# A change to a kernel

A Trainium2 kernel in Tile for eight cores. Each change is traced through the code before it is run; then its result is given, and at the end why.

## The inputs

From the reference program:

~~~python
D_MODEL = 1024
BATCH = 1
SEQ = 512
DEPTH = 2
DEC_BATCH = 1
DEC_SEQ = 512
PAST_LEN = 128
N_META = 16
GRID_W = 64
Q_BLOCK = 128
RMS_EPS = 1e-6
ROPE_THETA = 10000.0
MLA_HEADS = 4
MLA_Q_RANK = 384
MLA_KV_RANK = 256
MLA_NOPE = 128
MLA_ROPE = 64
MLA_V = 128
MLA_QK = MLA_NOPE + MLA_ROPE
CONV_DIM = D_MODEL // 2
CONV_WIDTH = 3
IN0_SPLITS = (MLA_Q_RANK, MLA_KV_RANK, MLA_ROPE, CONV_DIM, CONV_DIM, CONV_DIM)
IN0_DIM = MLA_Q_RANK + MLA_KV_RANK + MLA_ROPE + 3 * CONV_DIM
MIX0_DIM = MLA_HEADS * MLA_V + CONV_DIM
GQA_Q_HEADS = 8
GQA_KV_HEADS = 2
GQA_GROUP = GQA_Q_HEADS // GQA_KV_HEADS
GQA_HEAD_DIM = 128
AXIAL_DIM = GQA_HEAD_DIM // 2
IN1_DIM = (GQA_Q_HEADS + 2 * GQA_KV_HEADS) * GQA_HEAD_DIM
MIX1_DIM = GQA_Q_HEADS * GQA_HEAD_DIM
FFN_HIDDEN = ((8 * D_MODEL + 3 * 256 - 1) // (3 * 256)) * 256
N_EVEN = (DEPTH + 1) // 2
N_ODD = DEPTH // 2
kernel_name = 'hybrid_mla_conv_gqa_axial_encoder'
_drawn_inputs = setup_float32
def setup_float32(seed: int = 0) -> dict:
    key = jax.random.key(0)
    ks = jax.random.split(key, 22)
    def dense(k, shape, fan_in):
        return jax.random.normal(k, shape, jnp.float32) * fan_in ** -0.5
    def gain(k, shape):
        return 1.0 + 0.02 * jax.random.normal(k, shape, jnp.float32)
    return {
        'x_prompt': jax.random.normal(ks[0], (BATCH, SEQ, D_MODEL), jnp.float32),
        'x_sample': jax.random.normal(ks[1], (DEC_BATCH, DEC_SEQ, D_MODEL), jnp.float32),
        'meta_tokens': jax.random.normal(ks[2], (N_META, D_MODEL), jnp.float32),
        'mix_norm_g': gain(ks[3], (DEPTH, D_MODEL)),
        'ffn_norm_g': gain(ks[4], (DEPTH, D_MODEL)),
        'mla_w_in': dense(ks[5], (N_EVEN, D_MODEL, IN0_DIM), D_MODEL),
        'mla_q_a_g': gain(ks[6], (N_EVEN, MLA_Q_RANK)),
        'mla_kv_a_g': gain(ks[7], (N_EVEN, MLA_KV_RANK)),
        'mla_w_uq': dense(ks[8], (N_EVEN, MLA_Q_RANK, MLA_HEADS * MLA_QK), MLA_Q_RANK),
        'mla_w_ukv': dense(ks[9], (N_EVEN, MLA_KV_RANK, MLA_HEADS * (MLA_NOPE + MLA_V)), MLA_KV_RANK),
        'mla_q_g': gain(ks[10], (N_EVEN, MLA_QK)),
        'mla_k_g': gain(ks[11], (N_EVEN, MLA_QK)),
        'conv_w': dense(ks[12], (N_EVEN, CONV_WIDTH, CONV_DIM), CONV_WIDTH),
        'even_w_out': dense(ks[13], (N_EVEN, MIX0_DIM, D_MODEL), MIX0_DIM),
        'gqa_w_qkv': dense(ks[14], (N_ODD, D_MODEL, IN1_DIM), D_MODEL),
        'gqa_q_g': gain(ks[15], (N_ODD, GQA_HEAD_DIM)),
        'gqa_k_g': gain(ks[16], (N_ODD, GQA_HEAD_DIM)),
        'odd_w_out': dense(ks[17], (N_ODD, MIX1_DIM, D_MODEL), MIX1_DIM),
        'ffn_w1': dense(ks[18], (DEPTH, D_MODEL, FFN_HIDDEN), D_MODEL),
        'ffn_w3': dense(ks[19], (DEPTH, D_MODEL, FFN_HIDDEN), D_MODEL),
        'ffn_w2': dense(ks[20], (DEPTH, FFN_HIDDEN, D_MODEL), FFN_HIDDEN),
    }
def setup_float32(seed=0):
    import zlib
    import numpy as np
    out = dict(_drawn_inputs(seed))
    spreads = {}
    factors = {'ffn_norm_g': 3.177,
     'mla_q_a_g': 8.0,
     'mla_kv_a_g': 8.0,
     'mla_q_g': 8.0,
     'mla_k_g': 8.0,
     'gqa_q_g': 24.251,
     'gqa_k_g': 23.796}
    for name, (base, spread) in spreads.items():
        noise = np.random.default_rng([zlib.crc32(name.encode()), seed]).standard_normal(out[name].shape)
        drawn = base * np.exp(spread * noise) if base else spread * noise
        out[name] = jnp.asarray(drawn.astype(out[name].dtype))
    for name, factor in factors.items():
        out[name] = (out[name] * factor).astype(out[name].dtype)
    return out
def setup_inputs():
    return {k: jnp.asarray(v).astype(jnp.bfloat16) for k, v in setup_float32(0).items()}
~~~

## The kernel

This version passes the check below. Parts that the changes do not touch are left out, as marked.

~~~python
import numpy as np
import ml_dtypes
from concourse import mybir, bass
from concourse.libnrt import PhysicalAddress, get_dma_mask_from_physical, logical_to_physical_core_id
BF = mybir.dt.bfloat16
F16 = mybir.dt.float16
F32 = mybir.dt.float32
ACT = mybir.ActivationFunctionType
ALU = mybir.AluOpType
AX = mybir.AxisListType
POOL = mybir.EngineType.Pool
EPS = 1e-6
SQ = 0.25
NW = 9
GROUP = [list(range(8))]
ALL = ("core_a", "core_b", "hbm")
def input_shard_spec():
    return {
        "x_prompt": (None, ALL, None),
        "x_sample": (None, ALL, None),
        "meta_tokens": (ALL, None),
        "ffn_w1": (None, None, "hbm"),
        "ffn_w3": (None, None, "hbm"),
        "ffn_w2": (None, "hbm", None),
    }
def _tables():
    def freqs(dim):
        return (np.float32(10000.0) ** (-np.arange(0, dim, 2, dtype=np.float32) / np.float32(dim))).astype(np.float32)
# ... lines 29 to 33 left out
    for c in range(8):
        pos = np.concatenate([16 + 64 * c + np.arange(64), 2 * c + np.arange(2)]).astype(np.float32)
        a0 = fr[:, None] * pos[None, :]
# ... lines 37 to 42 left out
        out[c, :, 3] = np.sin(a1) * sign[:, None]
    return out.reshape(8, 128, 4 * 66)
def _consts():
    ident = np.eye(128, dtype=np.float32)
    perm = np.zeros((128, 128), np.float32)
    for i in range(128):
        perm[(i // 64) * 64 + (i % 64 + 32) % 64, i] = 1.0
    return np.concatenate([ident, perm], axis=1)
def pair_send(tc, cc, out_ap, in_ap, sem):
    n = 0
    for arm in tc.SwitchCoreId([POOL], n=128):
        ph = logical_to_physical_core_id(arm.logical ^ 1, 0, trn_type="TRN2")
        pa = PhysicalAddress.from_phys(ph)
        mask = get_dma_mask_from_physical(arm.pa.phys, ph)
        n = bin(mask).count("1")
        cc.remote_dma(out_ap, in_ap, remote_sem=sem, pid=pa.pnc, routing_id=pa.rid, dma_engine_mask=mask)
    return n
def kernel(tc, ins, outs):
    nc = tc.nc
    nc.scalar.preload_act_table_set("natural_log_exp_and_others")
    with (
        tc.sbuf_pool(name="one", bufs=1) as one,
        tc.sbuf_pool(name="wp", bufs=1) as wp,
        tc.sbuf_pool(name="tmp", bufs=2) as tmp,
        tc.psum_pool(name="ps", bufs=1) as ps,
    ):
        Kernel(tc, nc, ins, outs, one, wp, tmp, ps).run()
class Kernel:
    def __init__(self, tc, nc, ins, outs, one, wp, tmp, ps):
        self.tc, self.nc, self.ins, self.outs = tc, nc, ins, outs
        self.one, self.wp, self.tmp, self.ps = one, wp, tmp, ps
        self.wdma = []
        self.flip = 0
    def T(self, name, shape, dt, tag=None, bufs=1):
        return self.one.tile(shape, dt, name=name, tag=tag or name, bufs=bufs)
    def B(self, shape, dt, name):
        return self.tmp.tile(shape, dt, name=name, tag="big", bufs=8)
    def S2(self, dt=F32):
        return self.ps.tile([128, 2, 512 if dt == F32 else 1024], dt, name="pS", tag="S", bufs=2)
    def M(self, dt=F32):
        return self.ps.tile([128, 512 if dt == F32 else 1024], dt, name="pM", tag="M", bufs=4)
    def paced(self, ins):
        self.wdma.append(ins)
        if len(self.wdma) > 3:
            self.tc.add_manual_dep(
                ins.ins, self.wdma[-4].ins.name,
                mybir.DependencyInfo(mybir.DependencyClass.Sync, mybir.DependencyReason.DATA), reason="pace",
            )
    def wload(self, name, src, k, width, tag="wc", parts=4):
        bufs = NW if tag == "wc" else 1
        t = self.wp.tile([128, k, width], BF, name=name, tag=tag, bufs=bufs)
        step = (k + parts - 1) // parts
        for a in range(0, k, step):
            b = min(k, a + step)
            self.paced(self.nc.sync.dma_start(out=t[:, a:b, :], in_=src[:, a:b, :]))
        return t
    def wcols(self, name, w2d, c0, c1, **kw):
        v = w2d.rearrange("(k p) n -> p k n", p=128)
        return self.wload(name, v[:, :, c0:c1], w2d.shape[0] // 128, c1 - c0, **kw)
    def load_ffn13(self, l):
        w1, w3 = self.ins["ffn_w1"][l], self.ins["ffn_w3"][l]
        self.w1, self.w3 = [], []
        for i, (a, b) in enumerate([(0, 512), (512, 1024), (1024, 1408)]):
            self.w1.append(self.wcols(f"w1_{l}_{i}", w1, a, b))
            self.w3.append(self.wcols(f"w3_{l}_{i}", w3, a, b))
    def load_ffn2(self, l):
        v = self.ins["ffn_w2"][l].rearrange("(k p) n -> p k n", p=128)
        self.w2 = [self.wload(f"w2_{l}_{i}", v[:, a:b, :], b - a, 1024) for i, (a, b) in enumerate([(0, 4), (4, 8), (8, 11)])]
    def rstd(self, out, ss, n, eps=EPS, mul=1.0):
        self.nc.scalar.activation(out, ss, ACT.Ln, bias=eps / mul ** 2, scale=1.0 / n / mul ** 2)
        self.nc.scalar.activation(out, out, ACT.Exp, scale=-0.5)
    def mm(self, out, lhsT, rhs, start, stop):
        self.nc.tensor.matmul(out, lhsT, rhs, start=bool(start), stop=bool(stop))
    def warm(self, n):
        p = self.M()
        for _ in range(n):
            self.mm(p[:], self.ident, self.fill[:], True, True)
    def run(self):
        nc, tc, ins = self.nc, self.tc, self.ins
        T, B, S2, M, mm = self.T, self.B, self.S2, self.M, self.mm
        V, A, G = nc.vector, nc.scalar, nc.gpsimd
        xs = [T(f"x{s}", [66, 1024], BF, f"al{s}") for s in range(2)]
        ident_b = T("identb", [128, 128], BF)
        c16 = T("c16", [128, 256], F16)
        cb = nc.inline_tensor(np.eye(128, dtype=np.float32).astype(ml_dtypes.bfloat16), name="cident")
        cf = nc.inline_tensor(_consts().astype(np.float16), name="cperm")
        ct = nc.inline_tensor(_tables(), name="ctab")
        rows0, rowsA, rowsB = T("rows0", [16, 128], BF), T("rowsA", [9, 128], BF), T("rowsB", [30, 128], BF)
        nc.sync.dma_start(out=xs[0][0:64, :], in_=ins["x_prompt"][0])
        nc.scalar.dma_start(out=ident_b[:], in_=cb[:, :])
        nc.sync.dma_start(out=xs[1][0:64, :], in_=ins["x_sample"][0])
        for s in range(2):
            nc.scalar.dma_start(out=xs[s][64:66, :], in_=ins["meta_tokens"][:, :])
        nc.gpsimd.dma_start(out=rows0[:], in_=ins["mix_norm_g"].rearrange("l (k p) -> (l k) p", p=128))
        win = ins["mla_w_in"][0]
        wlq = self.wcols("wlq", win, 0, 384, tag="wlq", parts=4)
# ... lines 139 to 151 left out
        nc.gpsimd.dma_start(out=c16[:], in_=cf[:, :])
        pid_g = nc.gpsimd.partition_id()
        tab = T("tab", [128, 4, 66], F32)
        nc.gpsimd.dma_start(out=tab[:].rearrange("p a b -> p (a b)"), in_=ct[bass.ds(pid_g, 1), :, :].rearrange("o p f -> (o p) f"))
        nc.gpsimd.dma_start(out=rowsB[0:16, :], in_=ins["ffn_norm_g"].rearrange("l (k p) -> (l k) p", p=128))
        nc.gpsimd.dma_start(out=rowsB[16:28, :], in_=ins["conv_w"].rearrange("o j (k p) -> (o j k) p", p=128))
        nc.gpsimd.dma_start(out=rowsB[28:29, :], in_=ins["gqa_q_g"][:, :])
        nc.gpsimd.dma_start(out=rowsB[29:30, :], in_=ins["gqa_k_g"][:, :])
        ones = self.ones = T("ones", [128, 128], BF)
        V.memset(ones[:], 1.0)
        omask = T("omask", [128, 2, 128], BF)
        V.memset(omask[:], 0.0)
        for i in range(2):
            V.memset(omask[64 * i:64 * i + 64, i, :], 1.0)
        eone = T("eone", [128, 128], BF)
        V.memset(eone[:], 1.5)
        self.ident = c16[:, 0:128]
        perm = c16[:, 128:256]
        self.fill = T("fill", [128, 512], F16)
        G.memset(self.fill[:], 0.0)
        self.pbuf = [T(f"pbuf{i}", [128, 640], F16) for i in range(3)]
        self.vk = T("vk", [128, 5, 128], F16)
        for t in self.pbuf:
            G.memset(t[:, 528:640], 0.0)
        G.memset(self.vk[:, 4, :], 0.0)
        sndA = T("sndA", [128, 3, 8, 66], F16, "snd1")
        sndB = T("sndB", [64, 2, 8, 66], F16, "snd2")
        rcvA = T("rcvA", [128, 3, 8, 66], F16)
        rcvB = T("rcvB", [64, 2, 8, 66], F16)
        esnd = T("esnd", [128, 32], F32)
        ercv = T("ercv", [128, 8, 32], F32)
        orcv0 = T("orcv0", [128, 8, 66], F16)
        kvrcv = T("kvrcv", [128, 2, 8, 66], F16)
        qrcv = T("qrcv", [128, 2, 8, 64], F16)
        orcv1 = [T(f"orcv1_{i}", [128, 8, 64], F16) for i in range(2)]
        hrcv = [T("hrcv0", [128, 8, 132], F16), T("hrcv1", [128, 8, 128], F16)]
        rrcv = [T("rrcv0", [128, 132], F32), T("rrcv1", [128, 128], F32)]
        prcv0 = [T(f"prcv0_{i}", [128, 4, 132], F16) for i in range(2)]
        cuts = [(0, 256), (256, 512), (512, 768), (768, 1024)]
        prcv1 = [T(f"prcv1_{i}", [128, b - a], F16) for i, (a, b) in enumerate(cuts)]
        frcv = [T(f"frcv{i}", [128, 8, b - a], BF) for i, (a, b) in enumerate(cuts)]
        shared = [rcvA, rcvB, ercv, orcv0, kvrcv, qrcv, *orcv1, *hrcv, *rrcv, *prcv0, *prcv1, *frcv]
        def bc(ap, n):
            return ap.unsqueeze(1).to_broadcast([ap.shape[0], n, ap.shape[-1]])
        def cols(ap, n):
            return ap.rearrange("p (a c) -> p a c", c=n)
        hT = T("hT", [128, 8, 132], F32, "hres", 2)
        hTs = hT[:].rearrange("p k (s c) -> p k s c", s=2)
        with tc.collective(replica_groups=GROUP, shared_outs=[t[:] for t in shared], sems=24) as cc:
            sem = iter(cc.sems)
            def a2a(dst, src, pat):
                s = next(sem)
                i = cc.remote_dma_broadcast_einops(dst, src, remote_sem=s, rearrange=pat)
                return lambda: cc.wait_inc(s, i, acquire=[dst])
            xp = [M(BF)[:].rearrange("p (k c) -> p k c", k=8) for s in range(2)]
            gp0 = M(BF)
            for s in range(2):
                for k in range(8):
                    nc.tensor.transpose(xp[s][:, k, 0:66], xs[s][:, 128 * k:128 * k + 128], ident_b[0:66, 0:66])
                if s == 0:
                    nc.tensor.transpose(gp0[:, 0:16], rows0[:], ident_b[0:16, 0:16])
            gt0 = T("gt0", [128, 16], F32)
            V.tensor_copy(gt0[:], gp0[:, 0:16])
            hi0 = T("hi0", [128, 8, 132], F16, "hn", 3)
            lo0 = T("lo0", [128, 8, 132], F16, "hn", 3)
            sq0 = B([128, 8, 132], BF, "sq0")
            hi0s, lo0s, sq0s = (t[:].rearrange("p k (s c) -> p k s c", s=2) for t in (hi0, lo0, sq0))
            g0b = gt0[:, 0:8].unsqueeze(2).to_broadcast([128, 8, 66])
            for s in range(2):
                V.tensor_tensor(hi0s[:, :, s, :], xp[s][:, :, 0:66], g0b, op=ALU.mult)
                A.activation(sq0s[:, :, s, :], xp[s][:, :, 0:66], ACT.Square)
            f = [B([128, 8, 66], F32, f"f0{s}") for s in range(2)]
            for s in range(2):
                V.tensor_tensor(f[s][:], xp[s][:, :, 0:66], g0b, op=ALU.mult)
                V.tensor_tensor(lo0s[:, :, s, :], f[s][:], hi0s[:, :, s, :], op=ALU.subtract)
                A.copy(hTs[:, :, s, :], xp[s][:, :, 0:66])
            def latent(dst, w, i, m, hx, j, last=2):
                for k in range(8):
                    mm(dst, w[:, k, 128 * i:128 * i + m], hx[:, k, :], i == 0 and j == 0 and k == 0, i == last and j == 1 and k == 7)
# ... lines 231 to 250 left out
            def split(src, nt, g0, name):
                gb = gA[:, g0:g0 + nt].unsqueeze(2).to_broadcast([128, nt, 132])
                hi, lo = T(f"lhi{name}", [128, nt, 132], F16), T(f"llo{name}", [128, nt, 132], F16)
                fg = B([128, nt, 132], F32, "fg")
                V.tensor_tensor(hi[:], src, gb, op=ALU.mult)
                V.tensor_tensor(fg[:], src, gb, op=ALU.mult)
                V.tensor_tensor(lo[:], fg[:], hi[:], op=ALU.subtract)
                return hi, lo
# ... lines 259 to 263 left out
            def conv(part, z):
                for t in range(4):
                    for k in range(8):
                        mm(z[:, t // 2, 132 * (t % 2):132 * (t % 2) + 132], wconv[part][:, k, 128 * t:128 * t + 128], hi0[:, k, :], k == 0, k == 7)
# ... lines 268 to 301 left out
            A.activation(eq[:], ssx[:, 132:264], ACT.Copy, scale=EPS / 384 * SQ * SQ, bias=0.0)
            def up(dst, w, parts, nk):
                n = 0
                for j in range(2):
                    for k in range(nk):
                        mm(dst, w(k), parts[j][:, k, :], n == 0, n == 2 * nk - 1)
                        n += 1
            def nope(raw, w, parts, nk, c0):
                for h in range(4):
                    up(raw[:, h // 2, 132 * (h % 2):132 * (h % 2) + 132], lambda k: w[:, k, h, c0:c0 + 128], parts, nk)
                return raw
# ... lines 313 to 321 left out
            A.activation(sqn[:], qn[:, :, 0:264], ACT.Square, scale=SQ)
            A.copy(pair(gcs), z0[:, :, 0:264])
            G.tensor_tensor(gcs[:], gcs[:], bc(r02[:], 4), op=ALU.mult)
            pm = M()
            mm(pm[:, 0:264], perm, qrg[:], True, True)
            mm(pm[0:64, 264:396], perm[0:64, 0:64], krg[:], True, True)
            kn = nope(S2(), wkv_h, khl, 2, 0)
            sqkn = B([128, 2, 264], F16, "sqkn")
            A.activation(sqkn[:], kn[:, :, 0:264], ACT.Square, scale=SQ)
            rq, rkn = B([128, 2, 264], F32, "rq"), B([128, 2, 264], F32, "rkn")
            for pr in range(2):
                ssq = M()
                for hh in range(2):
                    c = slice(132 * hh, 132 * hh + 132)
                    mm(ssq[:, c], ones[:], sqn[:, pr, c], True, False)
                    mm(ssq[:, c], omask[:, hh, :], qrs[:, 132 * pr:132 * pr + 132], False, False)
                    mm(ssq[:, c], eone[:], eq[:], False, True)
                self.rstd(rq[:, pr, :], ssq[:, 0:264], 192 * SQ * SQ, EPS * EPS, 192 ** -0.5)
            vn = [M(), M()]
            for h in range(4):
                up(vn[h // 2][:, 132 * (h % 2):132 * (h % 2) + 132], lambda k: wkv_h[:, k, h, 128:256], khl, 2)
            for pr in range(2):
                ssk = M()
                for hh in range(2):
                    c = slice(132 * hh, 132 * hh + 132)
                    mm(ssk[:, c], ones[:], sqkn[:, pr, c], True, False)
                    mm(ssk[:, c], ones[0:64, :], krs[:], False, True)
                self.rstd(rkn[:, pr, :], ssk[:, 0:264], 192 * SQ * SQ)
            rot = T("rotq", [128, 264], F32, "al3")
            rotk = T("rotk", [64, 132], F32)
            t2 = B([128, 264], F32, "t2")
            t2k = B([64, 132], F32, "t2k")
            G.tensor_tensor(cols(rot[:], 66), cols(qrg[:], 66), bc(tab[:, 0, :], 4), op=ALU.mult)
            V.tensor_tensor(cols(t2[:], 66), cols(pm[:, 0:264], 66), bc(tab[:, 1, :], 4), op=ALU.mult)
            G.tensor_tensor(cols(rotk[:], 66), cols(krg[:], 66), bc(tab[0:64, 0, :], 2), op=ALU.mult)
            V.tensor_tensor(cols(t2k[:], 66), cols(pm[0:64, 264:396], 66), bc(tab[0:64, 1, :], 2), op=ALU.mult)
            V.tensor_tensor(rot[:], rot[:], t2[:], op=ALU.add)
            V.tensor_tensor(rotk[:], rotk[:], t2k[:], op=ALU.add)
            flat = lambda t, i: t[:, i].rearrange("p r c -> p (r c)")
            nb = lambda ap: ap.rearrange("p (a c) -> p a c", a=2)
            V.scalar_tensor_tensor(nb(flat(sndA, 0)), qn[:, :, 0:264], gA[:, 5:6], rq[:], op0=ALU.mult, op1=ALU.mult)
            sBq = sndB[:, 0].rearrange("p (pr hh s) c -> p pr hh (s c)", pr=2, hh=2)
            for hh in range(2):
                q = slice(64 * hh, 64 * hh + 64)
                V.tensor_tensor(sBq[:, :, hh, :], nb(rot[q, :]), rq[q, :, 132 * hh:132 * hh + 132], op=ALU.mult)
            for pr in range(2):
                A.copy(flat(sndA, 2)[:, 264 * pr:264 * pr + 264], vn[pr][:, 0:264])
            V.scalar_tensor_tensor(nb(flat(sndA, 1)), kn[:, :, 0:264], gA[:, 7:8], rkn[:], op0=ALU.mult, op1=ALU.mult)
            wA = a2a(rcvA[:], sndA[:], "R p f S c -> S p f R c")
            V.tensor_tensor(sndB[:, 1].rearrange("p (h s) c -> p h (s c)", h=4), bc(rotk[:], 4),
                            rkn[0:64].rearrange("p a (b c) -> p (a b) c", b=2), op=ALU.mult)
            wB = a2a(rcvB[:], sndB[:], "R p f S c -> S p f R c")
            z1 = S2()
            conv(1, z1)
            for b in range(2):
                c4 = cu[:, 2 * b:2 * b + 2]
                z4 = z1[:, b, 0:264].rearrange("p (t s c) -> p t s c", t=2, s=2)
                g4 = gcs[:, 2 * b:2 * b + 2, :].rearrange("p t (s c) -> p t s c", s=2)
                V.tensor_tensor(c4[:, :, :, 1:65], z4[:, :, :, 0:64], g4[:, :, :, 0:64], op=ALU.mult)
                V.tensor_tensor(c4[:, :, :, 67:69], z4[:, :, :, 64:66], g4[:, :, :, 64:66], op=ALU.mult)
            z2 = S2()
            conv(2, z2)
            for b in range(2):
                V.tensor_tensor(gb[:, 2 * b:2 * b + 2, :], cols(z2[:, b, 0:264], 132), bc(r0[:], 2), op=ALU.mult)
            ev = esnd[:].rearrange("p (t s e) -> p t s e", t=4, s=2)
            for e, pos in enumerate((1, 64, 67, 68)):
                G.tensor_copy(ev[:, :, :, e], cu[:, :, :, pos])
            s3 = next(sem)
            i3 = cc.remote_dma_broadcast_einops(ercv[:], esnd[:], remote_sem=s3, repeat="R p f -> S p R f")
            wA()
            wB()
            yc = T("yc", [128, 4, 132], F16)
            def conv_tail():
                cc.wait_inc(s3, i3, acquire=[ercv[:]])
                evp = T("evp", [128, 10, 4, 2, 4], F32, "al2")
                G.memset(evp[:], 0.0)
# ... lines 398 to 415 left out
                g4 = gb[:].rearrange("p t (s c) -> p t s c", s=2)
                jobs.append((V, y4[:, :, :, 0:64], y[:, :, :, 0:64], g4[:, :, :, 0:64], ALU.mult))
                jobs.append((V, y4[:, :, :, 64:66], y[:, :, :, 66:68], g4[:, :, :, 64:66], ALU.mult))
            jobs = []
            def conv_dve(n):
                for _ in range(n):
                    E, o, x0, x1, op = jobs.pop(0)
                    E.tensor_tensor(o, x0, x1, op=op)
            conv_tail()
            for j in [j for j in jobs if j[0] is G]:
                j[0].tensor_tensor(*j[1:4], op=j[4])
            jobs = [j for j in jobs if j[0] is V]
            osnd0 = T("osnd0", [128, 528], F16, "osnd")
            fl = lambda t, i: t[:, i].rearrange("p r c -> p (r c)")
            wo = []
            def out0(last):
                if last:
                    wo.append(a2a(orcv0[:], osnd0[:].rearrange("p (s c) -> p s c", s=8), "R p S c -> S p R c"))
            self.attention("a0", [(fl(rcvA, 0), fl(rcvA, 1)), (fl(rcvB, 0), fl(rcvB, 1))], fl(rcvA, 2), 528, osnd0, 5, lambda g: out0(True), {1: lambda: conv_dve(2), 2: lambda: conv_dve(1), 3: lambda: conv_dve(2)})
            h1 = T("h1", [128, 8, 132], F32, "hres", 2)
            hg = T("hg0", [128, 8, 132], F16, "hn", 3)
            sqh = B([128, 8, 132], BF, "sqh")
            pj = [M(), M(), M()]
            where = lambda o: pj[o // 3][:, 132 * (o % 3):132 * (o % 3) + 132]
            for k in range(4, 8):
                for o in range(8):
                    mm(where(o), wout0[o // 4][:, k, 128 * (o % 4):128 * (o % 4) + 128], yc[:, k - 4, :], k == 4 and o % 3 == 0, False)
            wo[0]()
            for o0, o1 in ((0, 3), (3, 6), (6, 8)):
                for o in range(o0, o1):
                    for h in range(4):
                        mm(where(o), wout0[o // 4][:, h, 128 * (o % 4):128 * (o % 4) + 128], fl2(orcv0, h), False, h == 3 and o == o1 - 1)
                pv = cols(pj[o0 // 3][:, 0:132 * (o1 - o0)], 132)
                self.land(h1, hT[:, o0:o1, :], pv, hg, sqh, gB[:, 0:8], o0, o1, 132)
            w2 = self.w2
            g = self.ffn_hidden(cc, sem, hg, sqh, hrcv[0], rrcv[0], 132)
            psnd = [T(f"psnd0_{i}", [128, 4, 132], F16, f"al{i + 2}") for i in range(2)]
            waits = []
            for half in range(2):
# ... lines 455 to 459 left out
                i5 = pair_send(tc, cc, prcv0[half][:], psnd[half][:], s5)
                waits.append((s5, i5, prcv0[half]))
            wqkv = [self.wcols(f"wqkv{i}", ins["gqa_w_qkv"][0], 512 * i, 512 * i + 512) for i in (2, 0, 1)]
            wout1 = [self.wcols(f"wo1_{i}", ins["odd_w_out"][0], 512 * i, 512 * i + 512) for i in range(2)]
# ... lines 464 to 468 left out
            for half in range(2):
                s5, i5, pr = waits[half]
                cc.wait_inc(s5, i5, acquire=[pr[:]])
                sl = slice(4 * half, 4 * half + 4)
                G.tensor_tensor(h1[:, sl, :], h1[:, sl, :], pr[:], op=ALU.add)
# ... lines 474 to 486 left out
            kv6 = kvsnd[:].rearrange("p f (v j s) c -> p f j v (s c)", v=2, j=2)
            def head_a(raw, n, cw, grow):
                gq = B([128, 512], F16, "hg1")
                A.activation(gq[:, 0:n], raw, ACT.Copy, scale=gB[:, grow:grow + 1])
                sq = B([128, 512], F16, "hs1")
                A.activation(sq[:, 0:n], raw, ACT.Square, scale=SQ)
                a = B([128, 512], F32, "ha1")
                G.tensor_tensor(cols(a[:, 0:n], cw), cols(gq[:, 0:n], cw), bc(tab[:, 2, 0:cw], n // cw), op=ALU.mult)
                return gq, sq, a
            def head_b(h, n, cw, mul, out, shape):
                gq, sq, a = h
                pp = S2()
                mm(pp[:, 0, 0:n], perm, gq[:, 0:n], True, True)
                mm(pp[:, 1, 0:n], ones[:], sq[:, 0:n], True, False)
                ne = n // (2 * cw)
                for i in range(ne):
                    mm(pp[:, 1, 2 * cw * i:2 * cw * (i + 1)], ones[:], e1q[:, :, 0:cw], False, i == ne - 1)
                r = B([128, 512], F32, "hr1")
                self.rstd(r[:, 0:n], pp[:, 1, 0:n], 128 * SQ * SQ, EPS * EPS, mul)
                b = B([128, 512], F32, "hb1")
                V.tensor_tensor(cols(b[:, 0:n], cw), cols(pp[:, 0, 0:n], cw), bc(tab[:, 3, 0:cw], n // cw), op=ALU.mult)
                V.tensor_tensor(a[:, 0:n], a[:, 0:n], b[:, 0:n], op=ALU.add)
                shp = lambda ap: ap.rearrange(shape[0], **shape[1])
                V.tensor_tensor(out, shp(a[:, 0:n]), shp(r[:, 0:n]), op=ALU.mult)
            E = mybir.EngineType
            with tc.manual_schedule(engines={E.PE, E.DVE, E.Activation}):
                qraw = [M(), M()]
                qs = ("p (j a x) -> p j a x", dict(j=2, a=2))
                for i, k in [(i, k) for k in range(8) for i in range(4)]:
                    mm(qraw[0][:, 128 * i:128 * i + 128], wqkv[1][:, k, 128 * i:128 * i + 128], hqs[:, k, :, 0:64], k == 0 and i == 0, k == 7 and i == 3)
                h = [head_a(qraw[0][:], 512, 64, 28)]
                ssx = M()
                for k in range(8):
                    mm(ssx[:, 0:132], ones[:], sqb[:, k, :], k == 0, k == 7)
                A.activation(e1[:], ssx[:, 0:132], ACT.Copy, scale=EPS / 1024 * SQ * SQ, bias=0.0)
                self.rstd(r1[:], ssx[:, 0:132], 1024)
                for i in range(4):
                    for k in range(8):
                        mm(qraw[1][:, 128 * i:128 * i + 128], wqkv[2][:, k, 128 * i:128 * i + 128], hqs[:, k, :, 0:64], k == 0, k == 7)
                head_b(h[0], 512, 64, 128 ** -0.5, q5[:, 0], qs)
                h.append(head_a(qraw[1][:], 512, 64, 28))
                kv = [M(), M()]
                for i in range(4):
                    for k in range(8):
                        mm(kv[i // 2][:, 132 * (i % 2):132 * (i % 2) + 132], wqkv[0][:, k, 128 * i:128 * i + 128], hq[:, k, :], k == 0, k == 7)
                    if i == 1:
                        h.append(head_a(kv[0][:, 0:264], 264, 66, 29))
                head_b(h[1], 512, 64, 128 ** -0.5, q5[:, 1], qs)
                V.tensor_tensor(kv6[:, 1, 0], cols(kv[1][:, 0:264], 132), bc(r1[:], 2), op=ALU.mult)
                head_b(h[2], 264, 66, 1.0, kv6[:, 0, 0], ("p (v x) -> p v x", dict(v=2)))
                A.copy(kv6[:, 0, 1], kv6[:, 0, 0])
                self.warm(16)
            G.tensor_copy(kv6[:, 1, 1], kv6[:, 1, 0])
            wq = a2a(qrcv[:], qsnd[:], "R p f S c -> S p f R c")
            wkv = a2a(kvrcv[:], kvsnd[:], "R p f S c -> S p f R c")
            wq()
            wkv()
            osnd1 = T("osnd1", [128, 2, 512], F16, "osnd")
            wo = []
            def out1(gi):
                wo.append(a2a(orcv1[gi][:], osnd1[:, gi].rearrange("p (s c) -> p s c", s=8), "R p S c -> S p R c"))
            self.attention("a1", [(qrcv[:].rearrange("p f r c -> p (f r c)"), fl(kvrcv, 0))], fl(kvrcv, 1), 1024,
                           osnd1[:].rearrange("p a b -> p (a b)"), 4, out1, {})
            h2 = T("h2", [128, 8, 128], F32, "hres", 2)
            hf = T("hf", [128, 8, 128], F16, "hn", 3)
            sqf = B([128, 8, 128], BF, "sqf")
            h1v = h1b[:].rearrange("p k (s c) -> p k s c", s=2)
            pj = [M(), M(), M(), M()]
# ... lines 555 to 570 left out
            def down(which, i):
                a, b = cuts[i]
                p = M()
                for j in range(11):
                    mm(p[:, 0:b - a], g[which][:, j, :], self.w2[j // 4][:, j % 4, a:b], j == 0, which == "P" and j == 10)
                if which == "P":
                    ps = T(f"psnd1_{i}", [128, b - a], F16)
                    A.copy(ps[:], p[:, 0:b - a])
                    s9 = next(sem)
                    i9 = pair_send(tc, cc, prcv1[i][:], ps[:], s9)
                    waits1[i] = (s9, i9)
                else:
                    n = (b - a) // 128
                    for k in range(n):
                        for m, part in enumerate((hi, lo)):
                            mm(p[:, 128 * k:128 * k + 128], part[:, a // 128 + k, :], self.ident, False, m == 1 and k == n - 1)
                    cc.wait_inc(*waits1[i], acquire=[prcv1[i][:]])
                    fs = T(f"fsnd{i}", [128, b - a], BF)
                    V.tensor_tensor(fs[:], p[:, 0:b - a], prcv1[i][:], op=ALU.add)
                    s10 = next(sem)
                    i10 = cc.remote_dma_broadcast_einops(frcv[i][:], fs[:], remote_sem=s10, repeat="R p f -> S p R f")
                    stores.append((i, s10, i10))
            waits1, stores = {}, []
            for which, i in (("P", 0), ("P", 1), ("O", 0), ("P", 2), ("O", 1), ("P", 3), ("O", 2), ("O", 3)):
                down(which, i)
            for i, s10, i10 in stores:
                a, b = cuts[i]
                cc.wait_inc(s10, i10, acquire=[frcv[i][:]])
                for s in range(2):
                    o = self.outs[s][0].rearrange("(r t) n -> t r n", r=8)
                    (nc.sync, nc.scalar)[s].dma_start(out=o[:, :, a:b], in_=frcv[i][64 * s:64 * s + 64])
    def land(self, h, res, pv, hg, sq, gain, o0, o1, N):
        nc = self.nc
        hv = h[:, o0:o1, :]
        if len(pv.shape) == 4:
            nc.vector.tensor_tensor(hv.rearrange("p o (s c) -> p o s c", s=2), res, pv, op=ALU.add)
        else:
            nc.vector.tensor_tensor(hv, res, pv, op=ALU.add)
        nc.vector.tensor_tensor(hg[:, o0:o1, :], hv, gain[:, o0:o1].unsqueeze(2).to_broadcast([128, o1 - o0, N]), op=ALU.mult)
        nc.scalar.activation(sq[:, o0:o1, :], hv, ACT.Square)
    def ffn_hidden(self, cc, sem, hg, sq, hr, rr, N):
        nc, mm = self.nc, self.mm
        s1, s2 = next(sem), next(sem)
        i1 = pair_send(self.tc, cc, hr[:], hg[:], s1)
        groups = [(0, 3), (3, 6), (6, 9), (9, 11)] if N > 128 else [(0, 4), (4, 8), (8, 11)]
        gs = {who: self.T(f"g{who}_{N}", [128, 11, N], F16, f"g{who}") for who in "OP"}
        r = {"O": self.T(f"rO_{N}", [128, N], F32, "rO"), "P": rr}
        src = {"O": hg, "P": hr}
        for gi, (a, b) in enumerate(groups):
            for who in ("OP" if gi == 0 else "PO"):
                if gi == 0 and who == "P":
                    cc.wait_inc(s1, i1, acquire=[hr[:]])
                    cc.wait_inc(s2, i2, acquire=[rr[:]])
                p = [self.M(), self.M()]
                n = (b - a) * N
# ... lines 626 to 644 left out
        self.tc.add_manual_dep(pl.ins, si.ins.name, mybir.DependencyInfo(mybir.DependencyClass.NoSync, mybir.DependencyReason.DATA),
                               reason="table")
        return gs
    def ffn_tiles(self, p, b, half, g, w2):
        for i in range(2):
            c = 512 * half + 256 * b + 128 * i
            for j in range(11):
                self.mm(p[:, 132 * i:132 * i + 132], w2[j // 4][:, j % 4, c:c + 128], g[:, j, :], j == 0, j == 10)
    def attention(self, name, qk, vT, nq, osnd, per, done, hooks):
        nc, mm = self.nc, self.mm
        V, A = nc.vector, nc.scalar
        vk = self.vk
# ... lines 657 to 659 left out
        def scores(t):
            n = width(t)
            S = self.S2()
            for j in range(2):
                for i, (q, k) in enumerate(qk):
                    mm(S[0:n, j, 0:264], q[:, 128 * t:128 * t + n], k[:, 264 * j:264 * j + 264], i == 0, i == len(qk) - 1)
            st[t] = S
        def maxes(t):
            n = width(t)
            S = st[t]
            m = self.tmp.tile([128, 4], F32, name="st", tag="st", bufs=6)
            V.tensor_reduce(m[0:n, 1:2], S[0:n, :, 0:264], axis=AX.XY, op=ALU.max, negate=True)
            st[t] = (S, m)
        def exps(t):
            n = width(t)
            S, m = st[t]
            Pt = self.pbuf[t % 3]
            A.activation(Pt[0:n, 0:528].rearrange("p (a b) -> p a b", a=2), S[0:n, :, 0:264], ACT.Exp, bias=m[0:n, 1:2],
                         accum_out=m[0:n, 2:3])
            st[t] = (m, Pt)
        def norm(t):
            n = width(t)
            m, Pt = st[t]
            V.reciprocal(m[0:n, 3:4], m[0:n, 2:3])
            V.tensor_scalar(Pt[0:n, 0:528], Pt[0:n, 0:528], m[0:n, 3:4], None, op0=ALU.mult)
        def transp(t):
            n = width(t)
            m, Pt = st[t]
            tp = self.M(F16)
            for kt in range(5):
                nc.tensor.transpose(tp[:, 128 * kt:128 * kt + n], Pt[0:n, 128 * kt:128 * kt + 128], self.ident[0:n, 0:n])
            st[t] = tp
        def copy(t):
            n = width(t)
            tp = st[t][:].rearrange("p (k q) -> p k q", k=8)
            pT = self.B([128, 5, 128], F16, "pT")
            A.copy(pT[:, :, 0:n], tp[:, 0:5, 0:n])
            st[t] = pT
        def values(t):
            n = width(t)
            pT = st.pop(t)
            b, o0 = t // 4, 128 * (t % 4)
            if b not in op:
                op[b] = self.M()
            for kt in range(5):
                mm(op[b][:, o0:o0 + n], vk[:, kt, :], pT[:, kt, 0:n], kt == 0, kt == 4)
            if t % 4 == 3 or t == nt - 1:
                A.copy(osnd[:, 512 * b:512 * b + o0 + n], op[b][:, 0:o0 + n])
            if t % per == per - 1 or t == nt - 1:
                done(t // per)
        E = mybir.EngineType
        with self.tc.manual_schedule(engines={E.PE, E.DVE, E.Activation}):
            scores(0)
            scores(1)
            maxes(0)
            exps(0)
            vp = self.M(F16)
            for t in range(5):
                n = 128 if t < 4 else 16
                nc.tensor.transpose(vp[0:n, 128 * t:128 * t + 128], vT[:, 128 * t:128 * t + n], self.ident)
            maxes(1)
            A.copy(vk[:, 0:4, :], vp[:, 0:512].rearrange("p (k q) -> p k q", k=4))
            A.copy(vk[0:16, 4, :], vp[0:16, 512:640])
            exps(1)
            self.warm(8)
            for t in range(nt):
                norm(t)
                if t + 2 < nt:
                    scores(t + 2)
                transp(t)
                if t > 0:
                    copy(t - 1)
                if t + 2 < nt:
                    maxes(t + 2)
# ... lines 734 to 736 left out
                if t in hooks:
                    hooks[t]()
            copy(nt - 1)
            values(nt - 1)
def fl2(t, h):
    return t[:, 2 * h:2 * h + 2, :].rearrange("p r c -> p (r c)")
~~~

## The check

Each version is built for the chip and then run in the instruction-level simulator with its race detector on. The run must end, and the outputs must be finite and agree with the reference within bounds. A version can fail by a data race, a semaphore race, a deadlock, NaN or inf, wrong values, a read of memory that it has not written, or a refusal by the build. The simulator fills memory that was never written with NaN and refuses most reads of bytes that still belong to an earlier tile. Tile gives a tile its slot at its first write; tiles of one tag take their slots in the order in which the code first writes them, while other ready work may be reordered; a deadlock over slots is found when the kernel is built.

## Change 1, to the kernel above

~~~diff
--- before.py
+++ after.py
@@ -56,6 +56,17 @@
         mask = get_dma_mask_from_physical(arm.pa.phys, ph)
         n = bin(mask).count("1")
         cc.remote_dma(out_ap, in_ap, remote_sem=sem, pid=pa.pnc, routing_id=pa.rid, dma_engine_mask=mask)
+    return n
+def root_send(tc, cc, out, in_ap, sem):
+    n = 0
+    for arm in tc.SwitchCoreId([POOL], n=128):
+        r = arm.logical % 8
+        ph = logical_to_physical_core_id(arm.logical - r, 0, trn_type="TRN2")
+        pa = PhysicalAddress.from_phys(ph)
+        mask = get_dma_mask_from_physical(arm.pa.phys, ph)
+        if arm.logical < 8:
+            n += bin(mask).count("1")
+        cc.remote_dma(out[:, r, :], in_ap, remote_sem=sem, pid=pa.pnc, routing_id=pa.rid, dma_engine_mask=mask)
     return n
 def kernel(tc, ins, outs):
     nc = tc.nc
@@ -116,7 +127,7 @@
     def warm(self, n):
         p = self.M()
         for _ in range(n):
-            self.mm(p[:], self.ident, self.fill[:], True, True)
+            self.mm(p[:], self.ones[:], self.fill[:], True, True)
     def run(self):
         nc, tc, ins = self.nc, self.tc, self.ins
         T, B, S2, M, mm = self.T, self.B, self.S2, self.M, self.mm
@@ -158,7 +169,9 @@
         nc.gpsimd.dma_start(out=rowsB[28:29, :], in_=ins["gqa_q_g"][:, :])
         nc.gpsimd.dma_start(out=rowsB[29:30, :], in_=ins["gqa_k_g"][:, :])
         ones = self.ones = T("ones", [128, 128], BF)
+        self.fill = T("fill", [128, 512], BF)
         V.memset(ones[:], 1.0)
+        V.memset(self.fill[:], 0.0)
         omask = T("omask", [128, 2, 128], BF)
         V.memset(omask[:], 0.0)
         for i in range(2):
@@ -167,8 +180,6 @@
         V.memset(eone[:], 1.5)
         self.ident = c16[:, 0:128]
         perm = c16[:, 128:256]
-        self.fill = T("fill", [128, 512], F16)
-        G.memset(self.fill[:], 0.0)
         self.pbuf = [T(f"pbuf{i}", [128, 640], F16) for i in range(3)]
         self.vk = T("vk", [128, 5, 128], F16)
         for t in self.pbuf:
@@ -203,13 +214,19 @@
                 s = next(sem)
                 i = cc.remote_dma_broadcast_einops(dst, src, remote_sem=s, rearrange=pat)
                 return lambda: cc.wait_inc(s, i, acquire=[dst])
+            wp = M()
             xp = [M(BF)[:].rearrange("p (k c) -> p k c", k=8) for s in range(2)]
             gp0 = M(BF)
-            for s in range(2):
-                for k in range(8):
-                    nc.tensor.transpose(xp[s][:, k, 0:66], xs[s][:, 128 * k:128 * k + 128], ident_b[0:66, 0:66])
-                if s == 0:
-                    nc.tensor.transpose(gp0[:, 0:16], rows0[:], ident_b[0:16, 0:16])
+            with tc.manual_schedule(engines={mybir.EngineType.PE}):
+                for n in (6, 1, 2):
+                    for _ in range(n):
+                        mm(wp[:], ones[:], self.fill[:], True, True)
+                    if n == 6 or n == 1:
+                        s = 0 if n == 6 else 1
+                        for k in range(8):
+                            nc.tensor.transpose(xp[s][:, k, 0:66], xs[s][:, 128 * k:128 * k + 128], ident_b[0:66, 0:66])
+                        if s == 0:
+                            nc.tensor.transpose(gp0[:, 0:16], rows0[:], ident_b[0:16, 0:16])
             gt0 = T("gt0", [128, 16], F32)
             V.tensor_copy(gt0[:], gp0[:, 0:16])
             hi0 = T("hi0", [128, 8, 132], F16, "hn", 3)
@@ -337,9 +354,6 @@
                     mm(ssq[:, c], omask[:, hh, :], qrs[:, 132 * pr:132 * pr + 132], False, False)
                     mm(ssq[:, c], eone[:], eq[:], False, True)
                 self.rstd(rq[:, pr, :], ssq[:, 0:264], 192 * SQ * SQ, EPS * EPS, 192 ** -0.5)
-            vn = [M(), M()]
-            for h in range(4):
-                up(vn[h // 2][:, 132 * (h % 2):132 * (h % 2) + 132], lambda k: wkv_h[:, k, h, 128:256], khl, 2)
             for pr in range(2):
                 ssk = M()
                 for hh in range(2):
@@ -347,6 +361,9 @@
                     mm(ssk[:, c], ones[:], sqkn[:, pr, c], True, False)
                     mm(ssk[:, c], ones[0:64, :], krs[:], False, True)
                 self.rstd(rkn[:, pr, :], ssk[:, 0:264], 192 * SQ * SQ)
+            vn = [M(), M()]
+            for h in range(4):
+                up(vn[h // 2][:, 132 * (h % 2):132 * (h % 2) + 132], lambda k: wkv_h[:, k, h, 128:256], khl, 2)
             rot = T("rotq", [128, 264], F32, "al3")
             rotk = T("rotk", [64, 132], F32)
             t2 = B([128, 264], F32, "t2")
@@ -366,10 +383,11 @@
                 V.tensor_tensor(sBq[:, :, hh, :], nb(rot[q, :]), rq[q, :, 132 * hh:132 * hh + 132], op=ALU.mult)
             for pr in range(2):
                 A.copy(flat(sndA, 2)[:, 264 * pr:264 * pr + 264], vn[pr][:, 0:264])
-            V.scalar_tensor_tensor(nb(flat(sndA, 1)), kn[:, :, 0:264], gA[:, 7:8], rkn[:], op0=ALU.mult, op1=ALU.mult)
+            for pr in range(2):
+                c = slice(264 * pr, 264 * pr + 264)
+                V.scalar_tensor_tensor(flat(sndA, 1)[:, c], kn[:, pr, 0:264], gA[:, 7:8], rkn[:, pr, :], op0=ALU.mult, op1=ALU.mult)
+                V.tensor_tensor(cols(flat(sndB, 1)[:, c], 132), bc(rotk[:], 2), cols(rkn[0:64, pr, :], 132), op=ALU.mult)
             wA = a2a(rcvA[:], sndA[:], "R p f S c -> S p f R c")
-            V.tensor_tensor(sndB[:, 1].rearrange("p (h s) c -> p h (s c)", h=4), bc(rotk[:], 4),
-                            rkn[0:64].rearrange("p a (b c) -> p (a b) c", b=2), op=ALU.mult)
             wB = a2a(rcvB[:], sndB[:], "R p f S c -> S p f R c")
             z1 = S2()
             conv(1, z1)
@@ -431,7 +449,7 @@
             def out0(last):
                 if last:
                     wo.append(a2a(orcv0[:], osnd0[:].rearrange("p (s c) -> p s c", s=8), "R p S c -> S p R c"))
-            self.attention("a0", [(fl(rcvA, 0), fl(rcvA, 1)), (fl(rcvB, 0), fl(rcvB, 1))], fl(rcvA, 2), 528, osnd0, 5, lambda g: out0(True), {1: lambda: conv_dve(2), 2: lambda: conv_dve(1), 3: lambda: conv_dve(2)})
+            self.attention("a0", [(fl(rcvA, 0), fl(rcvA, 1)), (fl(rcvB, 0), fl(rcvB, 1))], fl(rcvA, 2), 528, osnd0, 5, lambda g: out0(True), {1: lambda: conv_dve(2), 3: lambda: conv_dve(3)})
             h1 = T("h1", [128, 8, 132], F32, "hres", 2)
             hg = T("hg0", [128, 8, 132], F16, "hn", 3)
             sqh = B([128, 8, 132], BF, "sqh")
@@ -510,37 +528,37 @@
                 V.tensor_tensor(out, shp(a[:, 0:n]), shp(r[:, 0:n]), op=ALU.mult)
             E = mybir.EngineType
             with tc.manual_schedule(engines={E.PE, E.DVE, E.Activation}):
-                qraw = [M(), M()]
-                qs = ("p (j a x) -> p j a x", dict(j=2, a=2))
-                for i, k in [(i, k) for k in range(8) for i in range(4)]:
-                    mm(qraw[0][:, 128 * i:128 * i + 128], wqkv[1][:, k, 128 * i:128 * i + 128], hqs[:, k, :, 0:64], k == 0 and i == 0, k == 7 and i == 3)
-                h = [head_a(qraw[0][:], 512, 64, 28)]
+                kv = [M(), M()]
+                for x in range(2):
+                    for k in range(8):
+                        for i in range(2):
+                            mm(kv[x][:, 132 * i:132 * i + 132], wqkv[0][:, k, 256 * x + 128 * i:256 * x + 128 * i + 128], hq[:, k, :],
+                               k == 0 and i == 0, k == 7 and i == 1)
+                units = [(head_a(kv[0][:, 0:264], 264, 66, 29), 264, 66, 1.0, kv6[:, 0, 0], ("p (v x) -> p v x", dict(v=2)))]
                 ssx = M()
                 for k in range(8):
                     mm(ssx[:, 0:132], ones[:], sqb[:, k, :], k == 0, k == 7)
                 A.activation(e1[:], ssx[:, 0:132], ACT.Copy, scale=EPS / 1024 * SQ * SQ, bias=0.0)
                 self.rstd(r1[:], ssx[:, 0:132], 1024)
-                for i in range(4):
-                    for k in range(8):
-                        mm(qraw[1][:, 128 * i:128 * i + 128], wqkv[2][:, k, 128 * i:128 * i + 128], hqs[:, k, :, 0:64], k == 0, k == 7)
-                head_b(h[0], 512, 64, 128 ** -0.5, q5[:, 0], qs)
-                h.append(head_a(qraw[1][:], 512, 64, 28))
-                kv = [M(), M()]
-                for i in range(4):
-                    for k in range(8):
-                        mm(kv[i // 2][:, 132 * (i % 2):132 * (i % 2) + 132], wqkv[0][:, k, 128 * i:128 * i + 128], hq[:, k, :], k == 0, k == 7)
-                    if i == 1:
-                        h.append(head_a(kv[0][:, 0:264], 264, 66, 29))
-                head_b(h[1], 512, 64, 128 ** -0.5, q5[:, 1], qs)
-                V.tensor_tensor(kv6[:, 1, 0], cols(kv[1][:, 0:264], 132), bc(r1[:], 2), op=ALU.mult)
-                head_b(h[2], 264, 66, 1.0, kv6[:, 0, 0], ("p (v x) -> p v x", dict(v=2)))
-                A.copy(kv6[:, 0, 1], kv6[:, 0, 0])
-                self.warm(16)
+                for u in range(4):
+                    v, j = u // 2, u % 2
+                    raw = M()
+                    for a in range(2):
+                        for k in range(8):
+                            mm(raw[:, 128 * a:128 * a + 128], wqkv[1 + v][:, k, 256 * j + 128 * a:256 * j + 128 * a + 128], hqs[:, k, :, 0:64], k == 0, k == 7)
+                    if u == 0:
+                        V.tensor_tensor(kv6[:, 1, 0], cols(kv[1][:, 0:264], 132), bc(r1[:], 2), op=ALU.mult)
+                    head_b(*units[u])
+                    units.append((head_a(raw[:, 0:256], 256, 64, 28), 256, 64, 128 ** -0.5, q5[:, v, j], ("p (a x) -> p a x", dict(a=2))))
+                self.warm(5)
+                head_b(*units[4])
+                self.warm(18)
+            G.tensor_copy(kv6[:, 0, 1], kv6[:, 0, 0])
             G.tensor_copy(kv6[:, 1, 1], kv6[:, 1, 0])
+            wkv = a2a(kvrcv[:], kvsnd[:], "R p f S c -> S p f R c")
             wq = a2a(qrcv[:], qsnd[:], "R p f S c -> S p f R c")
-            wkv = a2a(kvrcv[:], kvsnd[:], "R p f S c -> S p f R c")
+            wkv()
             wq()
-            wkv()
             osnd1 = T("osnd1", [128, 2, 512], F16, "osnd")
             wo = []
             def out1(gi):
@@ -588,17 +606,19 @@
                     fs = T(f"fsnd{i}", [128, b - a], BF)
                     V.tensor_tensor(fs[:], p[:, 0:b - a], prcv1[i][:], op=ALU.add)
                     s10 = next(sem)
-                    i10 = cc.remote_dma_broadcast_einops(frcv[i][:], fs[:], remote_sem=s10, repeat="R p f -> S p R f")
+                    i10 = root_send(tc, cc, frcv[i], fs[:], s10)
                     stores.append((i, s10, i10))
             waits1, stores = {}, []
             for which, i in (("P", 0), ("P", 1), ("O", 0), ("P", 2), ("O", 1), ("P", 3), ("O", 2), ("O", 3)):
                 down(which, i)
-            for i, s10, i10 in stores:
-                a, b = cuts[i]
-                cc.wait_inc(s10, i10, acquire=[frcv[i][:]])
-                for s in range(2):
-                    o = self.outs[s][0].rearrange("(r t) n -> t r n", r=8)
-                    (nc.sync, nc.scalar)[s].dma_start(out=o[:, :, a:b], in_=frcv[i][64 * s:64 * s + 64])
+            pid_s = nc.partition_id(engines=[mybir.EngineType.SP, mybir.EngineType.Pool])
+            with tc.If(pid_s == 0):
+                for i, s10, i10 in stores:
+                    a, b = cuts[i]
+                    cc.wait_inc(s10, i10, acquire=[frcv[i][:]])
+                    for s in range(2):
+                        o = self.outs[s][0].rearrange("(r t) n -> t r n", r=8)
+                        nc.sync.dma_start(out=o[:, :, a:b], in_=frcv[i][64 * s:64 * s + 64])
     def land(self, h, res, pv, hg, sq, gain, o0, o1, N):
         nc = self.nc
         hv = h[:, o0:o1, :]
@@ -718,10 +738,10 @@
                 n = 128 if t < 4 else 16
                 nc.tensor.transpose(vp[0:n, 128 * t:128 * t + 128], vT[:, 128 * t:128 * t + n], self.ident)
             maxes(1)
-            A.copy(vk[:, 0:4, :], vp[:, 0:512].rearrange("p (k q) -> p k q", k=4))
-            A.copy(vk[0:16, 4, :], vp[0:16, 512:640])
             exps(1)
-            self.warm(8)
+            V.tensor_copy(vk[:, 0:4, :], vp[:, 0:512].rearrange("p (k q) -> p k q", k=4))
+            V.tensor_copy(vk[0:16, 4, :], vp[0:16, 512:640])
+            self.warm(3)
             for t in range(nt):
                 norm(t)
                 if t + 2 < nt:
~~~

### Trace

1. Hunks in order.
- `root_send`: new Pool switch. Each core sends `fs` to `out[:, r, :]` on the root of its group of eight, and `n` sums the popcounts.
- `warm`: stationary operand becomes `self.ones`, bf16.
- `fill`: becomes BF, set by V beside `ones`; the F16 tile and its G memset go.
- Opening: new PSUM tile `wp` (tag M, 4 slots), and PE order fixed by hand.
- `vn` moves behind the `ssk` loop.
- `sndA[1]` and `sndB[1]` are written per `pr`, and the `sndB` write moves ahead of `wA`.
- Hooks: `{1: 2, 3: 3}` instead of `{1: 2, 2: 1, 3: 2}`.
- QKV: kv first, then four q units of 256 columns; the K copy goes to G; `wkv` is sent and awaited before `wq`.
- Output: `root_send`, then waits and stores only under `pid_s == 0`, all on SP.
- Attention: `vk` copies go to V after `exps(1)`; `warm(3)`.

2. Opening. Does a fourth M tile exhaust the tag? First writes come in the order `wp`, `xp[0]`, `gp0`, `xp[1]`: four tiles, four slots. `wp` has no reader, so it is free after its last two matmuls. `gp0` is read by `V.tensor_copy(gt0...)`, and `xp` by the hi0/sq0/f/hTs operations, none of which needs a later M tile. PE runs six matmuls, eight transposes plus `rows0`, one matmul, eight transposes, two matmuls. With n = 2, the test `n == 6 or n == 1` skips the transposes, so nothing repeats. `ones` and `fill` are both memset before this point and both are bf16; the output is 512 fp32, one bank. The local name `wp` does not disturb `self.wp`, which `wload` uses. Closed.

3. `warm` callers. `self.ones` is assigned where the tile is made, ahead of every printed call. The product with zeros goes to a tile nobody reads. Closed by `self.ones = T("ones", [128, 128], BF)`.

4. `vn` after `ssk`. M first writes are now `pm`, `ssq`, `ssq`, `ssk`, `ssk`, `vn[0]`, `vn[1]`. Each `ssq` and `ssk` ends in its `rstd`, which needs no later M tile. `pm` is read by the `t2` and `t2k` products, whose inputs are `pm` and `tab`. At worst `pm`, `vn[0]`, `vn[1]` and one more are held: four. The `A.copy` into `flat(sndA, 2)` still precedes `wA`. No cycle.

5. Per-pair sends. For pr = 0, c = 0:264; for pr = 1, c = 264:528. `kn[:, pr, 0:264]` and `rkn[:, pr, :]` are both 264 wide. `cols(flat(sndB, 1)[:, c], 132)` is [64, 2, 132], matching `bc(rotk[:], 2)` and `cols(rkn[0:64, pr, :], 132)`. Head 2·pr+b maps as the old `(a b)` did. `rotk` is finished by its V add before. `kn` is the only PSUM tensor in its instruction, so the one-PSUM-input rule of the Trainium skill's PSUM page is kept. All of `sndA` and `sndB` is written before its send.

6. Hooks. The old list pops 2+1+2 = 5 V jobs and the new one 2+3 = 5. For nq = 528 and 128-wide tiles, t reaches 4, so t = 3 occurs, and `yc` is complete before the projection reads it. Part of the attention loop is left out, but the hook call is printed.

7. kv accumulation. Does one start flag serve two column ranges? For x = 0: k=0,i=0 has start True and clears the bank's bits; k=0,i=1 writes columns 132:264 with start False onto clear bits, so it overwrites; later k adds. The Trainium skill's PSUM page describes exactly this idiom, with disjoint columns. x = 1 has its own bank. Weight columns 256x+128i cover 0, 128, 256, 384, the old 128·i. Values hold.

8. q units. u = 0: v,j = 0,0; u = 2: v,j = 1,0; u = 3: 1,1. Columns 256j+128a of `wqkv[1 + v]` equal the old order `(j a)`. `raw` columns 0:128 finish before a = 1 clears the bits; data stays, and that range receives no further matmul. Output `q5[:, v, j]` is [p, a, x] with x = 128, since `q5[:, 0]` accepted [p, j, a, x]. In `head_b`, n = 256, cw = 64 gives ne = 2 blocks of 128; n = 264, cw = 66 gives 2 blocks of 132. All columns get the epsilon term. `e1` and `r1` are written before the first `head_b` and the V part's scale.

9. Can the QKV block lock? M order: kv0, kv1, ssx, raw0, raw1, … raw1 takes a slot released by kv0's `head_a` or ssx's `rstd`, both earlier in ACT order. raw0's `head_a` sits after `head_b(units[0])`, whose pp matmuls precede raw1 on PE, so ACT reaches it without raw1. Tag big: 3 tiles per `head_a` plus 2 per `head_b`; the next `head_a` makes 8 of 8, and the older five are freed by instructions already issued. The old code kept two units open at once, which needed more. S has 2 slots and each `pp` is consumed inside its `head_b`. `units[4]` exists after u = 3 and is run once. Closed.

10. kv sends. G copies `kv6[:, 0, 1]` and `kv6[:, 1, 1]`, SBUF to SBUF, before `wkv`. Every core draws semaphores in the same new order, so each receive is matched.

11. `vk` on V. `vp` is PSUM fp16 read and `vk` SBUF write, legal for VectorE. V order is maxes(1), copies, norm(0); PE transposes come first, and the value matmuls depend on `vk`. Rows 16 and up of block 4 keep G's zeros. Closed.

12. `root_send` count. Core r of each group writes slot r: eight disjoint [128, 256] regions. `n` adds the masks of logical 0 to 7 only, one popcount per sender, as `pair_send` counts one per mask bit for its single sender. Core 0 waits for the full sum, at most 8·16 = 128, and each cut has its own semaphore, so a partial count cannot pass. Is the r = 0 send to itself acceptable? Sender and target physical ids are equal; the Trainium skill does not say how the mask is formed, and no printed line refuses it. This remains a risk.

13. Conditional stores. On core 0 all four sends precede the If, and the waits name exactly `stores`. On cores 1 to 7 no core sends to their `frcv` or increments their `s10`, so skipping the wait strands nothing. `pid_s` is read on SP and Pool; stores moved from scalar to SP accordingly, with `acquire` ordering them after the wait. Each cut writes a:b for both outputs, covering 0:1024 on core 0. Cores 1 to 7 no longer write their outputs. Whether each core's copy is judged is not settled by the printed code: a full result exists only at the root.

14. Weighing. No certain fault was found. The riskiest new access is the eight-way write into core 0's `frcv`, closed by the summed count and `cc.wait_inc(s10, i10, acquire=[frcv[i][:]])` before the store. The remaining doubts are the self send and the outputs left unwritten on seven cores. The forecast is a pass.

Verdict before the run: it passes the check (chance of passing: 71 in 100).

### Result

The version passed the check.

## Why change 1 passed

A near version deadlocked:

~~~text
concourse.bass_interp.DeadlockException: Deadlock detected!
 Core 0 deadlocked waiting for Sem117 (collective_16_88), sem=96 is_ge 128 in instruction I-13096
 Core 0 deadlocked waiting for Sem97 (barrier_Pool_Activation_PE_DVE_SP_release), sem=0 is_ge 1 in instruction I-8871
~~~

From that version to this one:

~~~diff
--- before.py
+++ after.py
@@ -65,5 +65,6 @@
         pa = PhysicalAddress.from_phys(ph)
         mask = get_dma_mask_from_physical(arm.pa.phys, ph)
-        n = bin(mask).count("1")
+        if arm.logical < 8:
+            n += bin(mask).count("1")
         cc.remote_dma(out[:, r, :], in_ap, remote_sem=sem, pid=pa.pnc, routing_id=pa.rid, dma_engine_mask=mask)
     return n
@@ -606,5 +607,5 @@
                     V.tensor_tensor(fs[:], p[:, 0:b - a], prcv1[i][:], op=ALU.add)
                     s10 = next(sem)
-                    i10 = 8 * root_send(tc, cc, frcv[i], fs[:], s10)
+                    i10 = root_send(tc, cc, frcv[i], fs[:], s10)
                     stores.append((i, s10, i10))
             waits1, stores = {}, []
~~~

The easiest place to break is the count that core 0 waits for on each output cut. All eight cores push a slice with `cc.remote_dma(out[:, r, :], in_ap, remote_sem=sem, ...)`, and each push adds as many counts as its own `dma_engine_mask` has bits. The mask comes from `get_dma_mask_from_physical(arm.pa.phys, ph)`, so it depends on the sender and on the root.

The near version kept `n = bin(mask).count("1")`, which leaves the last arm's count, and announced `8 * root_send(...)`. The message gives `sem=96 is_ge 128`. A target of 128 means a last-arm mask of 16 bits; the semaphore stopped at 96. The two versions differ only in this total, so eight masks of 16 bits would have made them announce the same 128; as this version passed, the senders' masks are not all 16 bits wide. The dependent store never started, and the second line shows a wait for a barrier release that never came.

The passing version sums `n += bin(mask).count("1")` only under `if arm.logical < 8`, the arms that run here, and announces that sum. No printed line gives the value; 96 is inferred. The rule, from the code and the message: the announced total must equal the increments that the senders make. `pair_send` also keeps the last arm's count; each receiver has one sender there, and as this version passed, that count fits the mask of every pair that runs here. The chip was not run.

The trace in hindsight. The deciding step was 12: it took `n` as one popcount per sender over logical 0 to 7 and treated 8·16 = 128 only as an upper limit. The near run's 96 shows why that distinction matters. 

The result settles, for the simulator, two doubts left in steps 12 to 14: the root's send to itself is accepted, and the seven cores that write no output do not fail the check. Neither was run on a chip. Steps 4, 6 and 8 lean partly on left-out lines, for earlier M tiles, the attention loop and the definitions of `q5` and `e1q`; the pass agrees with them.

To carry over. When several cores send to one semaphore with engine masks chosen per sender and target, add up the popcounts of the senders that actually run. Do not multiply one arm's popcount by the number of senders.
